# A change to a kernel

A Trainium2 kernel in raw Bass. Each change is traced through the code before it is run; then its result is given, and at the end why.

## The inputs

From the reference program:

~~~python
D_MODEL = 1024
BATCH = 1
SEQ = 512
DEPTH = 2
CTX_LEN = 256
GRID_W = 64
Q_BLOCK = 128
ROPE_THETA = 10000.0
EPS = 1e-6
F_GROUPS = 4
F_GROUP_DIM = 128
F_WIDTH = F_GROUPS * F_GROUP_DIM
MLA_HEADS = 8
MLA_Q_RANK = 256
MLA_KV_RANK = 256
MLA_NOPE_DIM = 64
MLA_ROPE_DIM = 32
MLA_QK_DIM = MLA_NOPE_DIM + MLA_ROPE_DIM
MLA_V_DIM = 64
MLA_WIDTH = MLA_HEADS * MLA_V_DIM
GQA_HEADS = 8
GQA_KV_HEADS = 2
GQA_GROUP = GQA_HEADS // GQA_KV_HEADS
GQA_HEAD_DIM = 64
GQA_WIDTH = GQA_HEADS * GQA_HEAD_DIM
GQA_KV_WIDTH = GQA_KV_HEADS * GQA_HEAD_DIM
N_BRANCHES = 3
D_FF = 4 * D_MODEL
N_MOD = 6
KV_COLS = MLA_KV_RANK + MLA_ROPE_DIM + 2 * GQA_KV_WIDTH
KV_SPLITS = (MLA_KV_RANK, MLA_KV_RANK + MLA_ROPE_DIM, MLA_KV_RANK + MLA_ROPE_DIM + GQA_KV_WIDTH)
REST_SPLITS = (F_WIDTH, F_WIDTH + MLA_Q_RANK, F_WIDTH + MLA_Q_RANK + GQA_WIDTH)
IN_COLS = KV_COLS + F_WIDTH + MLA_Q_RANK + GQA_WIDTH + N_BRANCHES * D_MODEL
HEAD_DIM = 64
N_A_LAYERS = DEPTH // 2
MEM_HEADS = 4
def setup_inputs(seed=0):
    out = dict(first_inputs(seed))
    for name, value in second_inputs(seed + 1).items():
        if name != "x":
            out[name + "_2"] = value
    return out
def setup_inputs(seed=0):
    import zlib
    import numpy as np
    out = dict(_drawn_inputs(seed))
    spreads = {}
    factors = {'ctx': 7.273,
     'b_ada': 4.072,
     'b_gate': 8.0,
     'mla_q_g': 8.0,
     'mla_kv_g': 8.0,
     'w_uq': 6.29,
     'w_uk': 6.879,
     'gqa_q_g': 8.0,
     'gqa_k_g': 8.0,
     'a_norm_2': 3.991,
     'a_q_norm_2': 8.0,
     'a_k_norm_2': 7.757,
     'a_lambda_q1_2': 3.689,
     'a_subln_2': 7.095,
     'kv_norm_2': 8.0,
     'b_norm_2': 8.0,
     'mem_norm_2': 8.0,
     'mem_q_norm_2': 8.0,
     'mem_k_norm_2': 8.0}
    for name, (base, spread) in spreads.items():
        noise = np.random.default_rng([zlib.crc32(name.encode()), seed]).standard_normal(out[name].shape)
        drawn = base * np.exp(spread * noise) if base else spread * noise
        out[name] = __import__('jax').numpy.asarray(drawn.astype(out[name].dtype))
    for name, factor in factors.items():
        out[name] = (out[name] * factor).astype(out[name].dtype)
    return out
~~~

## The kernel

This version passes the check below. Parts that the changes do not touch are left out, as marked.

~~~python
from collections import namedtuple
from contextlib import ExitStack, contextmanager
import itertools
from math import sqrt
import numpy as np
import concourse.bass as bass
from concourse import mybir
F32 = mybir.dt.float32
F32R = mybir.dt.float32r
I32 = mybir.dt.int32
ALU = mybir.AluOpType
ACT = mybir.ActivationFunctionType
AX_X = mybir.AxisListType.X
ds = bass.ds
P = 128
D = 1024
KD = D // P
S, M = 512, 256
T = S + M
XT, CT, NT = S // P, M // P, T // P
# ... lines 21 to 23 left out
NOPE, ROT, QK = 64, 32, 96
# ... lines 25 to 30 left out
GATE_COL = QG_COL + 512
# ... lines 32 to 35 left out
HEADS = 2 * H
SLOTS = 2
SLOT = 36 * P
CREDIT = 32
DH = 6
# ... lines 41 to 52 left out
        self.sem, self.n = sem, 0
class Chain:
    def __init__(self, sem):
        self.sem, self.base, self.k = sem, 0, 0
    def link(self, eng, ins):
        self.k += 1
        ins.then_inc(self.sem, 1)
        eng.wait_ge(self.sem, self.base + self.k)
# ... lines 61 to 75 left out
    shape = list(v.shape)
    shape[axis] = n
    return v.to_broadcast(shape)
def build(nc, A, out):
    ctx = ExitStack()
    with ctx:
        def sb(name, *shape, dt=F32):
            return ctx.enter_context(nc.sbuf_tensor(name, [P, *shape], dt))
        places = {}
# ... lines 85 to 87 left out
        def rounded_view(name, within, at, *shape):
            return nc.alloc_sbuf_tensor_at(name, [P, *shape], F32R, offset=places[within] + 4 * at)
        def signal(name):
            return Signal(ctx.enter_context(nc.semaphore(name)))
        @contextmanager
        def block(join=True):
# ... lines 94 to 96 left out
        X = placed("X", NT, D)
        HT = placed("HT", KD, T)
        ring = [placed(f"ring{s}", SLOT) for s in range(SLOTS)]
        U = placed("U", 34128)
# ... lines 101 to 103 left out
        bgate = sb("bgate", 2, 3 * KD)
# ... lines 105 to 107 left out
        cst = sb("cst", 4)
        pick = sb("pick", 2, 2)
        def view(at, *shape):
            n = int(np.prod(shape))
            v = U[:, at:at + n]
            if len(shape) == 2:
                return v.rearrange("p (a b) -> p a b", b=shape[1])
            if len(shape) == 3:
                return v.rearrange("p (a b c) -> p a b c", b=shape[1], c=shape[2])
            return v
        P1 = view(0, NT, GATE_COL)
        O = view(0, NT, D)
        MIX = view(0, KD, T)
        at_ot = NT * GATE_COL
        OT = view(at_ot, KD, T)
        DFT = X[:, 0:XT, :].rearrange("p t (a n) -> p (t a) n", n=S)
        at_ft = at_ot + KD * T
        FT = view(at_ft, 4, T)
        CTT = view(at_ft + 4 * T, 4, T)
        at_att = at_ft + 8 * T
# ... lines 128 to 133 left out
        ps = ctx.enter_context(nc.psum_tensor("ps", [P, 8, 512], F32))
        x_d = nc.dram_tensor("x_scratch", (P, XT, D), F32).ap()
        hi_d = nc.dram_tensor("hi_scratch", (P, KD, T), F32).ap()
        mod_d = nc.dram_tensor("mod_scratch", (DEPTH, 2, 6 * D), F32).ap()
        LO = [rounded_view(f"w_lo{s}", f"ring{s}", 0, SLOT) for s in range(SLOTS)]
        HT_LO = rounded_view("ht_lo", "HT", 0, KD, T)
        ring_full = [signal(f"ring_full{s}") for s in range(SLOTS)]
        mm_done = signal("mm_done")
        evac_done = signal("evac_done")
        act_done = signal("act_done")
# ... lines 144 to 166 left out
        c_loaded = signal("c_loaded")
        bias_loaded = signal("bias_loaded")
        sil_ready = signal("sil_ready")
        bias_turned = signal("bias_turned")
        mod_turned = signal("mod_turned")
# ... lines 172 to 177 stand in the diff
        p_split = signal("p_split")
        pv_done = signal("pv_done")
        m_ready = signal("m_ready")
        m_taken = signal("m_taken")
        n_ready = signal("n_ready")
# ... lines 183 to 189 left out
        o_taken = signal("o_taken")
# ... lines 191 to 200 left out
        w_rounded = [signal(f"w_rounded{s}") for s in range(SLOTS)]
        w_split = [signal(f"w_split{s}") for s in range(SLOTS)]
        late_full = signal("late_full")
        credited = [mm_done, evac_done, act_done, dve_done, xn_ready, scores_ready, o_done]
        dve_chain = Chain(ctx.enter_context(nc.semaphore("dve_chain")))
# ... lines 206 to 211 left out
        def slot(s, k, n, at=0):
# ... lines 213 to 217 left out
        def parts(hi_l, lo_l, hi_r, lo_r):
            return [(hi_l, hi_r), (hi_l, lo_r), (lo_l, hi_r)]
        def split_operand(src, hi, lo, n):
            with block() as b:
                @b.scalar
                def _(act):
                    for k in range(KD):
                        act.activation(hi[:, k, 0:n], src[:, k, 0:n], ACT.Copy).then_inc(act_done.sem, 1)
                @b.vector
                def _(dve):
                    for k in range(KD):
                        dve.wait_ge(act_done.sem, act_done.n + k + 1)
                        last = dve.tensor_tensor(lo[:, k, 0:n], src[:, k, 0:n], hi[:, k, 0:n].bitcast(F32), ALU.subtract)
                    dve_chain.link(dve, last)
            act_done.n += KD
        def weight_parts(s, hi, width, k, n0, n1):
            def of(v):
                return v[:, 0:v.shape[1] // width * width].rearrange("p (k n) -> p k n", n=width)[:, k, n0:n1]
            return of(hi[s]), of(LO[s])
        at_stream = [0]
        def first_loads(sp, wait):
            if at_stream[0] < len(streams):
                _, _, issue = streams[at_stream[0]]
                for s in range(SLOTS):
# ... lines 242 to 248 stand in the diff
                @b.sync
                def _(sp):
                    for i in range(n // 2 - 1):
                        for s in range(SLOTS):
                            if macs:
                                macs.sp(sp, i * 2 + s)
                            sp.wait_ge(mm_done.sem, i * (2 * G) + mm_done.n + (s + 1) * G)
                            for d in issue(sp, s, i * 2 + s + 2):
                                d.then_inc(ring_full[s].sem, 16)
                    def free(s):
                        if macs:
                            macs.sp(sp, n - 2 + s)
                        sp.wait_ge(mm_done.sem, mm_done.n + (n - 1 + s) * G)
                    if loads:
                        loads(sp, free)
# ... lines 264 to 266 left out
                def _(pe):
                    def body(i):
                        for s in range(SLOTS):
                            pe.wait_ge(ring_full[s].sem, i * (16 * parts) + ring_full[s].n + 16 * parts)
                            for g in range(G):
                                if ready and i == s == 0:
                                    ready(pe, g)
                                if between:
                                    between(pe, (i * 2 + s) * G + g)
# ... lines 276 to 287 stand in the diff
                                        last = pe.matmul(ps[0:lhsT.shape[1], bank, 0:cols], lhsT, rhs,
                                                         start=(k == 0), stop=(k == len(pairs) - 1))
                                last.then_inc(mm_done.sem, 1)
                    loop(n, body)
                evac(b, n)
                if split:
                    name, cols, hi, pieces, *more = split
                    scale = more[0] if more else (None, None)
                    cols = cols if isinstance(cols, tuple) else (cols, cols)
                    def splitter(eng):
                        def body(i):
                            for s in range(SLOTS):
                                if name[s] is None:
                                    continue
                                one = cst[:, 1:2].to_broadcast([P, cols[s] // pieces])
                                eng.wait_ge(ring_full[s].sem, i * (16 * parts) + ring_full[s].n + 16 * parts)
                                for q in range(pieces):
                                    piece = slice(q * cols[s] // pieces, (q + 1) * cols[s] // pieces)
                                    w, h = ring[s][:, piece], hi[s][:, piece]
                                    if scale[s] is not None:
# ... lines 308 to 310 left out
                                    if name[s] == "vector":
                                        eng.tensor_copy(h, w).then_inc(w_rounded[s].sem, 1)
                                    elif name[s] == "gpsimd":
                                        eng.tensor_tensor(h, w, one, ALU.mult).then_inc(w_rounded[s].sem, 1)
                                    eng.wait_ge(w_rounded[s].sem, i * pieces + (w_rounded[s].n + q + 1))
                                    eng.tensor_tensor(LO[s][:, piece], w, h.bitcast(F32),
                                                      ALU.subtract).then_inc(w_split[s].sem, 1)
# ... lines 318 to 334 left out
        def loop(n, body):
            for i in range(n // 2):
                body(i)
# ... lines 338 to 340 left out
        def start():
            with block(False) as b:
                @b.sync
                def _(sp):
# ... lines 345 to 348 left out
                    sp.dma_start(X[:, 0:XT, :], A["x"].rearrange("a (t p) d -> p (a t) d", p=P)).then_inc(x_loaded.sem, 16)
                    first_loads(sp, lambda s: None)
                    sp.dma_start(X[:, XT:NT, :], A["ctx"].rearrange("a (t p) d -> p (a t) d", p=P)).then_inc(ctx_loaded.sem, 16)
                    sp.dma_start(rope[:, :, :], A["rope"].rearrange("(t p) c -> p t c", p=P)).then_inc(loaded.sem, 16)
                @b.scalar
                def _(act):
                    cc = stat[:, 0:16].rearrange("p (k c) -> p k c", c=2)
                    with nc.allow_non_contiguous_dma("columns of the conditionings"):
                        act.dma_start(cc[:, :, 0:1], A["c"].rearrange("a (k p) -> p k a", p=P)).then_inc(c_loaded.sem, 16)
                        act.dma_start(cc[:, :, 1:2], A["c_ctx"].rearrange("(k p a) -> p k a", p=P, a=1)).then_inc(c_loaded.sem, 16)
                    act.wait_ge(c_loaded.sem, 32)
                    act.activation(stat[:, 16:32], stat[:, 0:16], ACT.Silu).then_inc(sil_ready.sem, 1)
                @b.gpsimd
                def _(pool):
                    for sg in credited:
                        pool.sem_inc(sg.sem, CREDIT)
                @b.vector
                def _(dve):
                    dve.memset(cst[:, 0:1], EPS)
                    dve.memset(cst[:, 1:2], 1.0)
                    for i in range(2):
                        for j in range(2):
                            dve.memset(pick[:, i, j:j + 1], 1.0 if i == j else 0.0)
# ... lines 372 to 374 left out
        def ada_first():
            with block(False) as b:
                @b.tensor
                def _(pe):
                    pe.wait_ge(bias_loaded.sem, 48)
                    for l in range(DEPTH):
                        last = pe.transpose(ps[:, 7, l * 6 * KD:(l + 1) * 6 * KD], BIAS[0:6 * KD, l, :],
                                            ident[0:6 * KD, 0:6 * KD])
                    last.then_inc(bias_turned.sem, 1)
                    pe.wait_ge(sil_ready.sem, 1)
                @b.vector
                def _(dve):
                    dve.wait_ge(bias_turned.sem, 1)
                    turned = ps[:, 7, 0:DEPTH * 6 * KD].rearrange("p (l j) -> p l j", l=DEPTH)
                    for c in range(2):
                        for part in range(6):
                            js = slice(part * KD, (part + 1) * KD)
                            last = dve.tensor_scalar(modc[:, :, js, c], turned[:, :, js], float(part % 3 == 1), None, ALU.add)
                    dve_chain.link(dve, last)
            def mms(s, g, d):
                return [(5 + d, 512, [(sil[:, k, :], slot(s, KD, 512)[:, k, :]) for k in range(KD)])]
            def evac(b, n):
                @b.vector
                def _(dve):
                    for c in range(n):
                        dve.wait_ge(mm_done.sem, mm_done.n + c + 1)
                        dve.tensor_copy(MODROW[:, c * 512:(c + 1) * 512], ps[0:2, 5 + c % 2, :]).then_inc(evac_done.sem, 1)
# ... lines 402 to 404 left out
                def _(pe):
                    pe.wait_ge(evac_done.sem, evac_done.n)
                    for j in range(2 * KD):
                        t = pe.transpose(ps[:, 7, 2 * j:2 * j + 2], MODROW[:, j * P:(j + 1) * P], ident[0:2, 0:2])
                    t.then_inc(mod_turned.sem, 1)
                @b.vector
                def _(dve):
                    dve.wait_ge(mod_turned.sem, 1)
                    m = modc[:, 0, 0:2 * KD, :]
                    dve.tensor_tensor(m, m, ps[:, 7, 0:4 * KD].rearrange("p (a b) -> p a b", b=2),
                                      ALU.add).then_inc(mod_ready.sem, 1)
        MAC_W = [view(30144 + i * 1024, 2, 512) for i in range(2)]
        MAC_ACC = view(32192, 2, 512)
        MAC_ROW = view(33216, 512)
        class Macs:
# ... lines 420 to 427 left out
            def unit(self, slot_index):
# ... lines 429 to 464 left out
            def pieces(self, dve, slot_index, q0, q1):
# ... lines 466 to 468 left out
                for q in range(q0, q1):
# ... lines 470 to 474 left out
                    for i in range(2):
                        for c in range(self.conds):
                            w, by, acc = MAC_W[q % 2][:, i, :], sil[:, 2 * q + i, c:c + 1], MAC_ACC[:, c, :]
                            if q == i == 0:
                                ins = dve.tensor_scalar(acc, w, by, None, ALU.mult)
                            else:
                                ins = dve.scalar_tensor_tensor(acc, w, by, acc, ALU.mult, ALU.add)
# ... lines 482 to 529 left out
        SHIFT = stat[:, 122:128]
# ... lines 531 to 624 left out
                def _(act):
                    for t in range(NT):
                        root(act, p, t, t)
# ... lines 628 to 631 left out
                def _(sp):
                    store_hi(sp, p)
                @b.tensor
                def _(pe):
                    for t in range(NT):
                        turn_tile(pe, p, t, XNS[:, t, :], 2 * (t % 2))
                @b.scalar
                def _(act):
                    act.wait_ge(mod_ready.sem, 1)
                    for t in range(NT):
                        place_tile(act, p, 0, 0, t, 2 * (t % 2))
                @b.gpsimd
                def _(pool):
                    for t in range(NT):
                        rest_tile(pool, p, t)
# ... lines 647 to 651 left out
        def project(nt, width, col, dst, join=True, ready=None, macs=None):
            def mms(s, g, d):
                tokens = slice(g * P, (g + 1) * P)
                return [(4 + d, width, [p for k in range(KD) for p in parts(HT_HI[:, k, tokens], HT_LO[:, k, tokens],
                                                                           *weight_parts(s, PROJECT_W, width, k, 0, width))])]
            def evac(b, n):
                @b.scalar
                def _(act):
                    def body(i):
                        for s in range(2):
                            for g in range(nt):
                                d = s * nt + g
                                act.wait_ge(mm_done.sem, i * (2 * nt) + mm_done.n + d + 1)
                                act.activation(dst[:, g, ds(i * (2 * width) + col + s * width, width)],
                                               ps[:, 4 + d % 4, 0:width], ACT.Copy).then_inc(evac_done.sem, 1)
                    loop(n, body)
# ... lines 668 to 690 left out
                def _(sp):
                    sp.wait_ge(hi_stored.sem, hi_stored.n)
# ... lines 693 to 822 left out
                def _(pe):
                    for n, (srcs, evs) in enumerate(jobs):
                        pe.wait_ge(evac_done.sem, evac_done.n + n - 3)
                        for i, src in enumerate(srcs):
                            w = src.shape[1]
                            last = pe.transpose(ps[0:w, 2 * (n % 4) + i // 4, (i % 4) * P:(i % 4 + 1) * P], src,
                                                ident[:, :])
                        last.then_inc(mm_done.sem, 1)
# ... lines 831 to 843 left out
                def _(sp):
                    for after, dram, sbuf in stores:
                        sp.wait_ge(evac_done.sem, evac_done.n + after + 1)
                        sp.dma_start(dram, sbuf).then_inc(tile_stored[after % 2].sem, 16)
                    if stores:
                        for i in range(2):
                            sp.wait_ge(tile_stored[i].sem, tile_stored[i].n + 16 * sum(a % 2 == i for a, _, _ in stores))
# ... lines 851 to 897 left out
                def _(sp):
                    sp.wait_ge(mm_done.sem, mm_done.n + len(groups))
                    for d in streams[at_stream[0]][2](sp, 0, 0):
                        d.then_inc(ring_full[0].sem, 16)
# ... lines 902 to 919 left out
                def _(pool):
                    kr = P1[:, 0:nt, KR_COL:KR_COL + ROT]
                    for h in range(H):
                        last = pool.tensor_copy(KF[:, 0:nt, h, NOPE:QK], kr)
                    last.then_inc(ones_ready.sem, 1)
# ... lines 925 to 940 left out
        PL = [rounded_view(f"p_lo{i}", "ring1", i * 512, 512) for i in range(PB - 1)] + [
            rounded_view(f"p_lo{PB - 1}", "U", at_pr + PB * 512, 512)]
        NM = view(at_pr + 3072, 2, NT)
        NMT = rounded_view("max_rows", "U", at_pr + 3072 + 16, P)
        RX = [P1[:, 2 * i:2 * i + 2, 0:256] for i in range(2)]
        RC = [view(at_pr + 2560 + i * 256, 1, 256) for i in range(2)]
# ... lines 947 to 953 left out
        def attend(l, nq):
# ... lines 955 to 1009 left out
            with block(False) as b:
# ... lines 1011 to 1020 left out
                def _(pe):
# ... lines 1022 to 1050 left out
                    def scores(g):
# ... lines 1052 to 1058 left out
                        for i in range(2 if j == 6 else 1):
# ... lines 1060 to 1065 left out
                            else:
                                pairs = [(kh[:, k], qh[:, q]), (kl[0:HD + 1, k], ql[0:HD + 1, q])]
# ... lines 1068 to 1112 left out
                def _(act):
                    def piece(h, i):
# ... lines 1115 to 1117 left out
                        for what, tiles, at in piece_parts(h, i):
                            c0, c1 = tiles[0] * P, (tiles[-1] + 1) * P
# ... lines 1120 to 1136 left out
                    def inverse_sums(h, part):
                        r = h % 2 * HD
                        ones = slice(HD - r, P - r)
                        bank, rec, n = ((5 + h % 2, RX, S), (7, RC, M))[part]
# ... lines 1141 to 1146 left out
                    for n, (kind, h, i) in enumerate(prologue):
                        if kind == "piece":
                            piece(h, i)
                        if (t := value_tile(n)) is not None:
                            past(act, mm_done, v_mm, t + 1)
                            act.activation(VF[:, t, :], ps[:, 5 + t % 3, :], ACT.Copy).then_inc(evac_done.sem, 1)
# ... lines 1153 to 1159 left out
                def _(dve):
                    def piece_rest(h, i):
# ... lines 1162 to 1169 left out
                        for what, tiles, at in piece_parts(h, i):
                            c0, c1 = tiles[0] * P, (tiles[-1] + 1) * P
# ... lines 1172 to 1195 left out
                    def output(h, part):
                        r = h % 2 * HD
                        v, ones = slice(r, r + HD), slice(HD - r, P - r)
                        bank, rec, c0, c1 = ((5 + h % 2, RX, 0, S), (7, RC, S, T))[part]
# ... lines 1200 to 1204 left out
                        if part == ctx:
                            last.then_inc(o_taken.sem, 1)
# ... lines 1207 to 1225 left out
                    dve.wait_ge(o_taken.sem, o_0 + HEADS)
                @b.gpsimd
                def _(pool):
                    def rest(g):
# ... lines 1230 to 1235 left out
                        pool.tensor_tensor(PL[g % PB][:, :], PF[g % PB], PH[g % PB][:, :].bitcast(F32),
                                           ALU.subtract).then_inc(p_split.sem, 1)
                    def head_values(h, part):
# ... lines 1239 to 1242 left out
                        cols = slice(0, HD) if p == 0 else slice(HD, P)
# ... lines 1244 to 1248 left out
                        else:
                            pool.wait_ge(v_rounded.sem, vr_0 + n + 1)
                            pool.tensor_tensor(VB[p][:, :, cols], src, VA[p][:, :, cols].bitcast(F32),
                                               ALU.subtract).then_inc(v_split.sem, 1)
# ... lines 1253 to 1262 left out
            for sg in (st_ready, p_ready, p_split, pv_done):
# ... lines 1264 to 1268 left out
            for sg in (n_ready, n_taken, o_taken):
                sg.n += HEADS
            row_loaded.n += 16 * HEADS
            for sg in (j_ready, j_rounded, j_split):
                sg.n += piece_at[HEADS]
            for sg in (v_rounded, v_split):
                sg.n += values_at[HEADS]
            for sg in (mm_done, evac_done):
# ... lines 1277 to 1297 stand in the diff
                d = [sp.dma_start(w[:, br * KD:(br + 1) * KD, :],
                                  rows(A["w_in"][l])[:, :, ds(load * P + GATE_COL + br * D, P)]) for br in range(3)]
                d += [sp.dma_start(w[:, 24 + br * 4:28 + br * 4, :], rows(A[n][l], 4)[:, :, ds(load * P, P)])
                      for br, n in enumerate(("w_fo", "w_mo", "w_go"))]
                return d
# ... lines 1303 to 1359 stand in the diff
                    sp.dma_start(G_ROWS[:, who, :], mod_d[l, who, 2 * D:3 * D].partition_broadcast(P)).then_inc(g_loaded.sem, 16)
                sp.dma_start(WO1, rows(A["w_o"][l])[:, :, 512:1024]).then_inc(wo_loaded.sem, 16)
                for i, name in enumerate(("ln1_g", "ln1_b")):
                    sp.dma_start(GB_ROWS[:, i, :], A[name][l].partition_broadcast(P)).then_inc(gb_loaded.sem, 16)
                w1_chunk(sp, l, 1, 0)
                macs.sp(sp, KD)
# ... lines 1366 to 1376 stand in the diff
        TIMES = ALPHA * ALPHA
        def wo_bank(l, t):
            return 4 + 2 * (t % 2 if l else 1 - t % 2)
        def mix_xn(l, t):
            return XN if t < 3 - l else view(at_att + 4096 + t % 2 * D + D, D)
# ... lines 1382 to 1385 left out
        def mix_norm(l, nq, G, macs):
            order = ([(0, 0), (0, 1), (1, 0), (1, 1)] if l else [(0, 0), (1, 0), (0, 1), (1, 1)]) + [(t, h) for t in range(2, nq) for h in range(2)]
            place = {th: i for i, th in enumerate(order)}
            second = place[0, 1]
            late = mix_late(l).values()
            mixed, mixed_now = evac_done, evac_done.n
            p = tile_pass(nq, 2 * nq)
            wo_done, wo_taken = z_ready, z_taken
            with block(False) as b:
                @b.tensor
                def _(pe):
# ... lines 1397 to 1403 stand in the diff
                            pe.wait_ge(wo_loaded.sem, wo_loaded.n + 16)
                        if i == 2:
                            macs.pe(pe, KD - 1)
                            macs.all_taken(pe)
# ... lines 1408 to 1410 left out
                        for k in range(KD):
                            last = pe.matmul(ps[:, wo_bank(l, t) + h, :], MIX[:, k, t * P:(t + 1) * P], w[:, k, :],
# ... lines 1413 to 1417 left out
                def _(dve):
                    def residual(t, h):
                        i = place[t, h]
                        x = X[:, t, h * 512:(h + 1) * 512]
# ... lines 1422 to 1426 left out
                        dve.scalar_tensor_tensor(x, x, ALPHA, SUMS[:, h, :], ALU.mult, ALU.add).then_inc(wo_taken.sem, 1)
                        return i
                    def norms(t, i):
                        dve.wait_ge(wo_taken.sem, wo_taken.n + i + 1)
                        spread(dve, p, t, EPS, 2 * t)
                        if t == 0:
                            dve.wait_ge(gb_scaled.sem, gb_scaled.n + 2)
                        gain_bias(dve, t)
                        spread(dve, p, t, TIMES * EPS, 2 * t + 1)
# ... lines 1436 to 1442 stand in the diff
                        macs.take(dve, KD - 1)
                        norms(0, residual(0, 1))
                    else:
                        i = residual(0, 1)
                        macs.take(dve, KD - 1)
# ... lines 1448 to 1453 stand in the diff
                @b.scalar
                def _(act):
                    act.wait_ge(mixed.sem, mixed_now)
                    act.wait_ge(ring_full[1].sem, ring_full[1].n + 16)
                    for q in range(W_PIECES // 2):
                        two = slice(q * 2 * WN // W_PIECES, (q + 1) * 2 * WN // W_PIECES)
                        act.activation(W_HI[1][:, two], ring[1][:, two], ACT.Copy).then_inc(w_rounded[1].sem, 1)
                    for t in range(nq):
                        if t == 2:
                            macs.all_taken(act)
# ... lines 1464 to 1470 left out
                        act.activation(mix_xn(l, t), X[:, t, :], ACT.Identity, scale=RSTD[:, t:t + 1],
                                       bias=SHIFT[:, t:t + 1]).then_inc(xn_ready.sem, 1)
                @b.gpsimd
                def _(pool):
# ... lines 1475 to 1477 left out
                    for q in range(W_PIECES):
                        piece = slice(q * WN // W_PIECES, (q + 1) * WN // W_PIECES)
                        pool.wait_ge(w_rounded[1].sem, w_rounded[1].n + q // 2 + 1)
                        last = pool.tensor_tensor(W_LO[1][:, piece], ring[1][:, piece], W_HI[1][:, piece].bitcast(F32),
                                                  ALU.subtract)
                    last.then_inc(w_split[1].sem, 1)
# ... lines 1484 to 1498 left out
        CH = 4
        CHUNKS = DFF // (CH * P)
        WN = KD * CH * P
        W_PIECES = 8
# ... lines 1503 to 1510 left out
        def w1_chunk(sp, l, s, c):
            sp.dma_start(slot(s, KD, CH * P), rows(A["w1"][l])[:, :, c * CH * P:(c + 1) * CH * P]).then_inc(ring_full[s].sem, 16)
        def w2_chunk(sp, l, s, c, halves=1):
            n = CH // halves
            for i in range(halves):
                first = (c * CH + i * n) * P
                sp.dma_start(slot(s, n, D, i * n * D), A["w2"][l][first:first + n * P, :].rearrange(
                    "(k p) n -> p k n", k=n)).then_inc((late_full if i else ring_full[s]).sem, 16)
        def mlp(l, nq, mix, wo_done_at):
            halves = [(0, 512), (512, T)] if nq == NT else [(0, 512)]
            nh = len(halves)
            first_halves = [(c, c + 256) for c in range(0, nq * P, 256)]
            G, Z = CH * nh, 2 * nq
# ... lines 1524 to 1530 left out
            rounded, split = w_rounded, w_split
# ... lines 1532 to 1548 left out
            with block(False) as b:
                @b.sync
                def _(sp):
                    sp.wait_ge(z_ready.sem, wo_done_at)
                    w1_chunk(sp, l, W1, 1)
                    sp.wait_ge(ht_ready.sem, mix.ht + nq)
# ... lines 1555 to 1571 left out
                if more:
# ... lines 1573 to 1575 left out
                    def _(sp):
                        sp.dma_start(x_d, X[:, 0:XT, :]).then_inc(x_stored.sem, 16)
                @b.tensor
                def _(pe):
# ... lines 1580 to 1599 left out
                    def products(z, c, s, tiles, start, stop):
                        t, h = z // 2, z % 2
                        pairs = [pair for k in tiles for pair in parts(
# ... lines 1603 to 1643 left out
                def _(act):
                    def relu(c, g):
                        c0, c1 = halves_of(c)[g // CH]
# ... lines 1647 to 1755 left out
                def _(pool):
                    for t in late.values():
                        rest_tile(pool, mix, t)
                    for n, t in enumerate(mem):
                        rest_tile(pool, p, t, n)
                    for t in range(nq):
                        rest_tile(pool, p, t, first + t)
# ... lines 1763 to 1897 left out
            def mms(s, g, d):
                return [(d, S, [p for k in range(KD) for p in parts(
                    *weight_parts(s, w_hi, tiles * P, k, g * P, (g + 1) * P), part_of(src[0], k, slice(0, S)), part_of(src[1], k, slice(0, S)))])]
# ... lines 1901 to 1914 left out
                    def _(pool):
                        for g in range(2 * tiles):
                            pool.wait_ge(evac_done.sem, evac_done.n + g + 1)
                            pool.tensor_tensor(lo[:, g, :], dst[:, g, :], hi[g][:, :].bitcast(F32), ALU.subtract)
# ... lines 1919 to 2018 left out
                    def _(sp):
                        first_loads(sp, lambda i: sp.wait_ge(mm_done.sem, mm_done.n + (i + 1) * XT))
                    @b.scalar
                    def _(act):
                        self.round(act, 1)
# ... lines 2024 to 2822 left out
                def _(act):
                    entry.place(act, XT + 1)
                @b.gpsimd
                def _(pool):
                    for t in range(XT, NT):
                        entry.rest(pool, t)
# ... lines 2829 to 2841 left out
                def _(act):
                    for s in range(2):
                        for g in range(4):
                            act.wait_ge(mm_done.sem, mm_done.n + s * 4 + g + 1)
                            dst = QM2[:, g, :] if s else MK[1][:, g % 2, g // 2 * 256:g // 2 * 256 + 256]
                            act.activation(dst, ps[:, g, 0:256], ACT.Copy).then_inc(evac_done.sem, 1)
# ... lines 2848 to 2860 left out
                def _(dve):
                    dve.wait_ge(evac_done.sem, evac_done.n)
                    norms.squares(dve, range(2))
                    norms.means(dve)
                    norms.normed(dve)
                    norms.gained(dve)
                    dve.sem_inc(heads_normed.sem, 1)
# ... lines 2868 to 2873 left out
                def _(act):
                    act.wait_ge(ring_full[0].sem, ring_full[0].n + 16)
                    for q in range(4):
                        piece = slice(q * tiles * 2 * P, (q + 1) * tiles * 2 * P)
                        act.activation(w_hi[0][:, piece], ring[0][:, piece], ACT.Copy).then_inc(w_rounded[0].sem, 1)
# ... lines 2879 to 2921 left out
            def _(sp):
                sp.dma_start(out.rearrange("a (t p) d -> p (a t) d", p=P), X[:, 0:XT, :]).then_inc(stored.sem, 16)
                sp.wait_ge(stored.sem, stored.n + 16)
# ... lines 2925 to 2963 left out
~~~

## The check

Each version is built for the chip and then run in the instruction-level simulator with its race detector on. The run must end, and the outputs must be finite and agree with the reference within bounds. A version can fail by a data race, a semaphore race, a deadlock, NaN or inf, wrong values, a read of memory that it has not written, or a refusal by the build. The simulator fills memory that was never written with NaN and refuses most reads of bytes that still belong to an earlier tile.

## Change 1, to the kernel above

~~~diff
--- before.py
+++ after.py
@@ -172,6 +172,9 @@
         mod_ready = signal("mod_ready")
         x_stored = signal("x_stored")
         x_back = signal("x_back")
+        x_first = signal("x_first")
+        ot_rounded = signal("ot_rounded")
+        ot_split = signal("ot_split")
         st_ready = signal("st_ready")
         p_ready = signal("p_ready")
         p_rounded = signal("p_rounded")
@@ -242,7 +245,7 @@
                     wait(s)
                     for d in issue(sp, s, s):
                         d.then_inc(ring_full[s].sem, 16)
-        def gemm(G, mms, evac, depth, split=None, join=True, ready=None, loads=None, macs=None, behind=None, between=None):
+        def gemm(G, mms, evac, depth, split=None, join=True, ready=None, loads=None, macs=None, behind=None, between=None, pieced=None):
             n, parts, issue = streams[at_stream[0]]
             at_stream[0] += 1
             with block(join) as b:
@@ -276,12 +279,13 @@
                                 if macs and g == (2 if G == 3 else 1):
                                     macs.pe(pe, i * 2 + s - 1)
                                 pe.wait_ge(evac_done.sem, i * (2 * G) + evac_done.n + s * G + g + 1 - depth)
-                                for m, (bank, cols, pairs) in enumerate(mms(s, g, (s * G + g) % depth)):
+                                unit = (i * 2 + s,) if pieced else ()
+                                for m, (bank, cols, pairs) in enumerate(mms(s, g, (s * G + g) % depth, *unit)):
                                     for k, (lhsT, rhs) in enumerate(pairs):
                                         piece = None
-                                        if split and split[3] == 6 and m == 0 and k in (0, 12) and g < 3:
-                                            piece = 2 * g + k // 12
-                                        elif split and split[3] == 4 and g == 0 and k % 6 == 0:
+                                        if pieced:
+                                            pieced(pe, i * 2 + s, g, m, k)
+                                        if split and g == 0 and k % 6 == 0:
                                             piece = k // 6
                                         if piece is not None:
                                             pe.wait_ge(w_split[s].sem, i * split[3] + (w_split[s].n + piece + 1))
@@ -1277,21 +1281,25 @@
                 sg.n += NT
             r_ready.n += HEADS * (1 + ctx)
             hi_back.n += 64
-        SIG = [view(KD * T + 24 * P + i * 512, 512) for i in range(3)]
-        ACC = view(at_att + KD * T, 512)
+        OT_HI = rounded_view("ot_hi", "X", 0, KD, T)
+        OT_LO = rounded_view("ot_lo", "U", at_ot, KD, T)
+        SIG = view(at_att + KD * T, 512), view(at_att + KD * T + 512, 256)
+        at_y = KD * T + 24 * P
+        Y_W = [[[rounded_view(f"y_w_hi{s}{i}_{at}", "U", at, n * P) for at, n in places] for i, places in enumerate(of)]
+               for s, of in enumerate((([(at_y, 4)], [(at_y + 4 * P, 4)]),
+                                       ([(at_y + 8 * P, 4)], [(at_y + 12 * P, 1), (33728, 3)])))]
         GATE_HT = rounded_view("gate_ht_hi", "U", at_att, KD, T)
         GATE_W = [rounded_view(f"gate_w_hi{s}", "U", at, 24 * P) for s, at in enumerate((KD * T, at_ft + 4 * T))]
         def hi_again(sp, k):
             sp.dma_start(GATE_HT[:, k:k + 2, :].bitcast(F32), hi_d[:, k:k + 2, :]).then_inc(hi_back.sem, 16)
-        def x_again(l, nq):
-            sp = nc.sync
+        def x_again(sp, l):
+            x = A["x"].rearrange("a (t p) d -> p (a t) d", p=P) if l == 0 else x_d
+            sp.dma_start(X[:, 0:2, :], x[:, 0:2]).then_inc(x_first.sem, 16)
+            sp.dma_start(X[:, 2:XT, :], x[:, 2:XT]).then_inc(x_back.sem, 16)
             if l == 0:
-                sp.dma_start(X[:, 0:XT, :], A["x"].rearrange("a (t p) d -> p (a t) d", p=P)).then_inc(x_back.sem, 16)
                 sp.dma_start(X[:, XT:NT, :], A["ctx"].rearrange("a (t p) d -> p (a t) d", p=P)).then_inc(x_back.sem, 16)
-                x_back.n += 32
-            else:
-                sp.dma_start(X[:, 0:XT, :], x_d).then_inc(x_back.sem, 16)
-                x_back.n += 16
+            x_first.n += 16
+            x_back.n += 16 if l else 32
         def gates_issue(l):
             def issue(sp, s, load):
                 w = slot(s, 36, P)
@@ -1303,57 +1311,113 @@
             return issue
         def gated(l, nq, macs):
             halves = [(0, 512), (512, T)] if nq == NT else [(0, 512)]
-            G = 3 * len(halves)
-            ins = [lambda k, c: FT[:, k, c[0]:c[1]], lambda k, c: OT[:, k, c[0]:c[1]],
-                   lambda k, c: OT[:, 4 + k, c[0]:c[1]]]
-            def mms(s, g, d):
-                br, c = g % 3, halves[g // 3]
+            G, N, H2 = 3 * len(halves), KD, 2 * KD
+            PIECES = 8
+            def order(u):
+                if u < N - 1:
+                    return [(br, c) for c in halves for br in range(3)]
+                return [(br, c) for c in halves for br in (1, 2)] + [(0, c) for c in halves]
+            def pieces_of(u):
+                return [(br, what) for br in ((0, 1, 2) if u < N - 1 else (1, 2, 0)) for what in (0, 1, "y")
+                        if br or what != "y"]
+            def columns_of(br, what):
+                return slice((24 + 4 * br) * P, (28 + 4 * br) * P) if what == "y" else slice((2 * br + what) * 4 * P,
+                                                                                            (2 * br + what + 1) * 4 * P)
+            def parts_of(s, br, what):
+                cols = columns_of(br, what)
+                if what != "y":
+                    return [(cols, GATE_W[s][:, cols])]
+                at, out = cols.start, []
+                for hi in Y_W[s][br - 1]:
+                    out.append((slice(at, at + hi.shape[1]), hi[:, :]))
+                    at += hi.shape[1]
+                return out
+            def y_weights(s, br, k):
+                for cols, hi in parts_of(s, br, "y"):
+                    at = columns_of(br, "y").start + k * P - cols.start
+                    if 0 <= at < hi.shape[1]:
+                        return hi[:, at:at + P], LO[s][:, cols.start + at:cols.start + at + P]
+            def mms(s, g, d, u):
+                br, c = order(u)[g]
                 w, n = slot(s, 36, P), c[1] - c[0]
                 gates = [p for k in range(KD) for p in parts(*weight_parts(s, GATE_W, P, br * KD + k, 0, P),
                                                              GATE_HT[:, k, c[0]:c[1]], HT_LO[:, k, c[0]:c[1]])]
-                return [(2 * br, n, gates),
-                        (2 * br + 1, n, [(w[:, 24 + br * 4 + k, :], ins[br](k, c)) for k in range(4)])]
+                if br == 0:
+                    out = [(w[:, 24 + k, :], FT[:, k, c[0]:c[1]]) for k in range(4)]
+                else:
+                    out = [p for k in range(4) for p in parts(*y_weights(s, br, k),
+                                                              OT_HI[:, (br - 1) * 4 + k, c[0]:c[1]],
+                                                              OT_LO[:, (br - 1) * 4 + k, c[0]:c[1]])]
+                return [(2 * d, n, gates), (2 * d + 1, n, out)]
+            def pieced(pe, u, g, m, k):
+                br, c = order(u)[g]
+                if c != halves[0]:
+                    return
+                what = k // 12 if m == 0 and k in (0, 12) else "y" if m and br and k == 0 else None
+                if what is not None:
+                    s = u % 2
+                    pe.wait_ge(w_split[s].sem, w_split[s].n + u // 2 * PIECES + pieces_of(u).index((br, what)) + 1)
             def evac(b, n):
                 @b.scalar
                 def _(act):
-                    def body(i):
-                        for s in range(2):
-                            for g in range(G):
-                                br, (c0, c1) = g % 3, halves[g // 3]
-                                act.wait_ge(mm_done.sem, i * (2 * G) + mm_done.n + s * G + g + 1)
-                                act.activation(SIG[br][:, 0:c1 - c0], ps[:, 2 * br, 0:c1 - c0], ACT.Sigmoid,
-                                               bias=bgate[:, g // 3, ds(i * 2 + s + br * KD, 1)]).then_inc(act_done.sem, 1)
-                    loop(n, body)
+                    act.wait_ge(pv_done.sem, pv_done.n)
+                    for j in range(KD):
+                        act.wait_ge(o_taken.sem, o_taken.n - H2 + 2 * j + 2)
+                        act.activation(OT_HI[:, j, 0:nq * P], OT[:, j, 0:nq * P], ACT.Copy).then_inc(ot_rounded.sem, 1)
+                    for u in range(n):
+                        for g, (br, (c0, c1)) in enumerate(order(u)):
+                            act.wait_ge(mm_done.sem, mm_done.n + u * G + g + 1)
+                            act.wait_ge(evac_done.sem, evac_done.n + u * G + g)
+                            act.activation(SIG[c0 // 512][:, 0:c1 - c0], ps[:, 2 * (g % 3), 0:c1 - c0], ACT.Sigmoid,
+                                           bias=bgate[:, 0, ds(u + br * KD, 1)]).then_inc(act_done.sem, 1)
+                @b.gpsimd
+                def _(pool):
+                    one = cst[:, 1:2].to_broadcast([P, 4 * P])
+                    for u in range(n):
+                        s = u % 2
+                        pool.wait_ge(ring_full[s].sem, ring_full[s].n + (u // 2 + 1) * 16 * 6)
+                        for q, (br, what) in enumerate(pieces_of(u)):
+                            for cols, hi in parts_of(s, br, what):
+                                last = pool.tensor_tensor(hi, ring[s][:, cols], one[:, 0:hi.shape[1]], ALU.mult)
+                            last.then_inc(w_rounded[s].sem, 1)
+                            pool.wait_ge(w_rounded[s].sem, w_rounded[s].n + u // 2 * PIECES + q + 1)
+                            for cols, hi in parts_of(s, br, what):
+                                last = pool.tensor_tensor(LO[s][:, cols], ring[s][:, cols], hi.bitcast(F32), ALU.subtract)
+                            last.then_inc(w_split[s].sem, 1)
                 @b.vector
                 def _(dve):
-                    for i in range(n // 2):
-                        for s in range(2):
-                            for g in range(G):
-                                br, (c0, c1) = g % 3, halves[g // 3]
-                                dve.wait_ge(act_done.sem, i * (2 * G) + act_done.n + s * G + g + 1)
-                                y, sig = ps[:, 2 * br + 1, 0:c1 - c0], SIG[br][:, 0:c1 - c0]
-                                acc = ACC[:, 0:c1 - c0]
-                                mix = MIX[:, ds(i * 2 + s, 1), c0:c1].rearrange("p a b -> p (a b)")
-                                if br == 0:
-                                    dve.wait_ge(evac_done.sem, i * (2 * G) + evac_done.n + s * G + g)
-                                    dve.tensor_tensor(acc, sig, y, ALU.mult).then_inc(evac_done.sem, 1)
-                                else:
-                                    dve_chain.link(dve, dve.tensor_tensor(sig, sig, y, ALU.mult))
-                                    dve.wait_ge(evac_done.sem, i * (2 * G) + evac_done.n + s * G + g)
-                                    dve.tensor_tensor(acc if br == 1 else mix, acc, sig, ALU.add).then_inc(evac_done.sem, 1)
-                                if g == 1:
-                                    macs.take(dve, i * 2 + s - 1)
-                                    macs.pieces(dve, i * 2 + s, 0, 2)
-                                if g == 2:
-                                    macs.pieces(dve, i * 2 + s, 2, 4)
+                    for j in range(KD):
+                        dve.wait_ge(ot_rounded.sem, ot_rounded.n + j + 1)
+                        dve.tensor_tensor(OT_LO[:, j, 0:nq * P], OT[:, j, 0:nq * P], OT_HI[:, j, 0:nq * P].bitcast(F32),
+                                          ALU.subtract).then_inc(ot_split.sem, 1)
+                    for u in range(n):
+                        begun = set()
+                        for g, (br, (c0, c1)) in enumerate(order(u)):
+                            dve.wait_ge(act_done.sem, act_done.n + u * G + g + 1)
+                            gate, y = SIG[c0 // 512][:, 0:c1 - c0], ps[:, 2 * (g % 3) + 1, 0:c1 - c0]
+                            mix = MIX[:, u, c0:c1]
+                            if c0 in begun:
+                                dve_chain.link(dve, dve.tensor_tensor(gate, gate, y, ALU.mult))
+                                dve.wait_ge(evac_done.sem, evac_done.n + u * G + g)
+                                dve.tensor_tensor(mix, mix, gate, ALU.add).then_inc(evac_done.sem, 1)
+                            else:
+                                dve.tensor_tensor(mix, gate, y, ALU.mult).then_inc(evac_done.sem, 1)
+                            begun.add(c0)
+                            if g == 1:
+                                macs.take(dve, u - 1)
+                                macs.pieces(dve, u, 0, 2)
+                            if g == 2:
+                                macs.pieces(dve, u, 2, 4)
             def ready(pe, g):
                 if g == 0:
                     pe.wait_ge(hi_back.sem, hi_back.n)
-                if g == 1:
-                    pe.wait_ge(o_taken.sem, o_taken.n)
+                if g in (1, 2):
+                    pe.wait_ge(ot_split.sem, ot_split.n + 4 * g)
             def loads(sp, free):
                 free(0)
                 sp.dma_start(slot(0, KD, 512), rows(A["w_o"][l])[:, :, 0:512]).then_inc(ring_full[0].sem, 16)
+                sp.wait_ge(mm_done.sem, mm_done.n + N * G - len(halves))
+                x_again(sp, l)
                 free(1)
                 sp.wait_ge(mac_stored.sem, 16 * (macs.row_base + 2))
                 for who in range(2):
@@ -1366,11 +1430,15 @@
             nc.sync.wait_ge(pv_done.sem, pv_done.n)
             for d in streams[at_stream[0]][2](nc.sync, 1, 1):
                 d.then_inc(ring_full[1].sem, 16)
-            x_again(l, nq)
             nc.sync.wait_ge(o_taken.sem, o_taken.n)
             nc.gpsimd.wait_ge(j_ready.sem, j_ready.n)
-            gemm(G, mms, evac, 3, (("gpsimd", "gpsimd"), 24 * P, GATE_W, 6), False, ready, loads, macs)
+            gemm(G, mms, evac, 3, None, False, ready, loads, macs, pieced=pieced)
             act_done.n += KD * G
+            for sg in (ot_rounded, ot_split):
+                sg.n += KD
+            for s in range(SLOTS):
+                w_rounded[s].n += PIECES * N // 2
+                w_split[s].n += PIECES * N // 2
             return G
         WO1 = view(at_att, KD, 512)
         SUMS = view(at_att + 4096, 2, 512)
@@ -1397,7 +1465,7 @@
                     for i, (t, h) in enumerate(order):
                         if i == 0:
                             pe.wait_ge(ring_full[0].sem, ring_full[0].n + 16)
-                            pe.wait_ge(mixed.sem, mixed_now - G + 3)
+                            pe.wait_ge(mixed.sem, mixed_now - G // 3 + 1)
                         if i == 1:
                             pe.wait_ge(mixed.sem, mixed_now)
                         if i == second:
@@ -1436,7 +1504,7 @@
                         dve.tensor_scalar(SHIFT[:, t:t + 1], MV[:, t, 0:1], RSTD[:, t:t + 1], -1.0, ALU.mult,
                                           ALU.mult).then_inc(scales_ready.sem, 1)
                     dve.wait_ge(g_loaded.sem, g_loaded.n + 32)
-                    dve.wait_ge(x_back.sem, x_back.n)
+                    dve.wait_ge(x_first.sem, x_first.n)
                     residual(0, 0)
                     if l == 0:
                         residual(1, 0)
@@ -1448,6 +1516,7 @@
                         norms(0, i)
                         residual(1, 0)
                     norms(1, residual(1, 1))
+                    dve.wait_ge(x_back.sem, x_back.n)
                     for t in range(2, nq):
                         residual(t, 0)
                         norms(t, residual(t, 1))
~~~

### Trace

1. The hunks, in order.
   - New semaphores `x_first`, `ot_rounded`, `ot_split`.
   - `gemm` gains `pieced`; `mms` gets a unit index; the 6-piece waits on `w_split` go.
   - `OT_HI` lies over X, `OT_LO` over OT; `SIG` moves within U and `Y_W` is new; `ACC` goes.
   - `x_again` is split over `x_first` and `x_back` and moves into `loads`.
   - `gated` gets a new group order, three-term products for branches 1 and 2, a pool splitter with 8 pieces, and accumulation in MIX. The bias index becomes `bgate[:, 0, ...]`.
   - `mix_norm` changes its `mixed` wait and its X waits.

2. Space in U, in floats. GATE_COL is 544+512+256+512 = 1824, so `at_ot` = 10944, `at_ft` = 17088 and `at_att` = 23232. `GATE_W[0]` is 6144..9216 and `GATE_W[1]` is 20160..23232. `Y_W` takes 9216..10880 and 33728..34112. GATE_HT ends at 29376; SIG is 29376..29888 and 29888..30144; MAC_W starts at 30144 and MAC_ROW ends at 33728. U ends at 34128, so the new views are disjoint from the live gate buffers. OT_HI needs 8*768 = 6144 floats, exactly the size of X.

3. Does the comprehension variable `places` spoil `rounded_view`? A comprehension variable has its own scope, so the function still sees the dictionary. The names carry s, i and at, and are unique.

4. OT split. Scalar waits for `pv_done.n`, then `o_taken.n - 16 + 2j + 2`; j=0 needs two heads and j=7 all 16. Each pair fills 128 partitions. Vector waits for `ot_rounded` and writes `OT_LO` over OT element for element. Vector finished its outputs beforehand with `dve.wait_ge(o_taken.sem, o_0 + HEADS)`. PE waits for 4 at g=1 and 8 at g=2, which covers k 0..3 and 4..7. These waits also cover banks 2 to 5, which attention may still have been reading. This closes.

5. Piece counts. Unit 0 has (0,0),(0,1),(1,0),(1,1),(1,y),(2,0),(2,1),(2,y): 8. Unit 7 starts with branches 1 and 2 and ends with branch 0: still 8. The PE wait is `w_split + u//2*8 + index + 1`; unit 4 starts from 16. Each slot gains 32 over 4 units, which is `PIECES * N // 2`. The wait applies only to the first half, which each branch meets before its second half. Branch 0's output weights, columns 24P..28P, are not split, so LO leaves them intact. The pool rewrites hi buffers at u+2 only after the slot's reload, issued behind `mm_done` of unit u.

6. PSUM and SIG. G is 6 or 3, so d equals g%3 and banks 2d, 2d+1 agree for all engines. Depth 3 protects the banks. Scalar waits for `evac_done + u*G + g` before writing SIG, so the previous vector read is over. MIX read-modify-write waits for the same count. Vector has one PSUM operand per instruction.

7. Can `loads` deadlock? It waits for `mm_done.n + 8*G - len(halves)` before `free(1)` issues `macs.sp(7)`. With G=6, four groups of unit 7 must finish. If vector blocks at g=1 in `macs.pieces(7)`, evacuations 0 and 1 are complete. PE group 3 needs one evacuation of that unit, so groups 0..3 finish and sync proceeds. With G=3 two groups suffice. This closes as far as the printed lines show.

8. X reload. The last `len(halves)` groups are branch 0 and read FT, not OT_HI, so X is free. `x_first` covers tiles 0 and 1, and `x_back` is waited for before tile 2. In `mix_norm`, the count is `mixed_now - G//3 + 1`: one below the end at G=6, where (0,h0) is complete, and the end itself at G=3.

9. In layer 1, OT_HI for j=7 reaches float 7*768+512 = 5888, so X tiles 4 and 5 are overwritten and not reloaded. Whether later code reads them as context is in omitted lines; this stays open.

10. Bias index. Formerly the second half used `bgate[:, 1]`; now both halves use row 0. The loading of bgate is omitted. If the rows differ, context gates change; if they are copies, nothing does. This also stays open.

11. Who used 33728..34112 before? Attention has `RC = [view(at_pr + 2560 + i * 256, 1, 256)]` and `NMT` at `at_pr + 3088`, 128 floats. U's 34128 matches `at_pr + 3216` exactly, giving `at_pr` = 30912. That inference puts RC[1] at 33728..33984 and NMT at 34000..34128, so both overlap the tail of `Y_W[1][1]`.

12. Is that tail free when pool writes it? NMT is read by sync's DMAs into the rows of the score matmuls, which precede `pv_done`. RC is different: scalar writes reciprocals of context sums from bank 7 after the PV products, and vector reads them in `output(h, ctx)` before `o_taken`. With 16 heads the last head, 15, would use RC[1] if indexed by parity; the exact index line is omitted.

13. What does pool wait for? Outside the block it has only `nc.gpsimd.wait_ge(j_ready...)`. Unit 0 needs ring_full[0]. Unit 1 needs ring_full[1]+96, whose DMA sync issues after `pv_done.n`, ahead of `nc.sync.wait_ge(o_taken...)`. Its other waits are on its own `w_rounded`. None gives an order after the last `o_taken`. The old SIG/ACC in gated were written by scalar and vector, and the MAC buffers come behind sync's `o_taken` wait, so this exposure is new. In time, 15 pieces come first, but elapsed time is not an ordering.

14. Forecast. The arithmetic, the banks, the piece counts and the sync chain hold. The weak place is pool's unit 1 write at 33728 against layer 0's last context reciprocals, which only `pv_done` precedes. It would be met before the value risks in steps 9 and 10. It rests on the inferred address and omitted index, so a pass remains quite possible; the likeliest failure is an unordered access.

Verdict before the run: it fails with a data race (chance of passing: 50 in 100).

### Result

The version failed with a data race.

~~~text
RaceCondition: Single-core race (core 0)
WRITE(y_w_hi11_33728_86) without proper synchronization with prior op READ(U) which is DVE instruction #560, but this WRITE is only synchronized with DVE instructions through #555.
Prior Instruction I-5416 : DVE TensorScalarPtr wait:S[dve_chain]>=183 out=[dt.float32@U_set+2217920:[[34128, 64], [1, 256]]] in=[dt.float32@ps_set+3584:[[4096, 64], [1, 256]], 2, dt.float32@U_set+33728:[[34128, 64], [1, 256]]] op0=AluOpType.subtract reverse0=False op1=AluOpType.mult reverse1=False apply_transpose=False is_tensor_scalar_addr=False is_scalar_tensor_tensor=True is_tensor_tensor_scan=False negate_second_output=False  update:S[dve_chain]++1
Current Instruction I-7824 :  PL TensorTensor out=[dt.float32r@y_w_hi11_33728_86_set:[[384, 128], [1, 384]]] in=[dt.float32@ring1_set+4224:[[4608, 128], [1, 384]], dt.float32@cst_set+1:[[4, 128], [0, 384]]] op=AluOpType.mult  update:S[w_rounded1]++1
~~~

## Trying a fix

Steps 11 to 13 found this. I-7824 is the pool's write of `y_w_hi11_33728_86` from `ring1`. DVE #560 reads the same floats, `RC[1]`, and the pool is ordered only through #555. Unit 1 has to wait for the last `o_taken`; unit 0 touches no `RC`.

~~~diff
--- before.py
+++ after.py
@@ -1377,4 +1377,6 @@
                         s = u % 2
                         pool.wait_ge(ring_full[s].sem, ring_full[s].n + (u // 2 + 1) * 16 * 6)
+                        if u == 1:
+                            pool.wait_ge(o_taken.sem, o_taken.n)
                         for q, (br, what) in enumerate(pieces_of(u)):
                             for cols, hi in parts_of(s, br, what):
~~~

The last context output increments `o_taken` after the reads of `RC[1]`, so the full count orders them before the pool's first write at 33728. Vector's outputs need nothing from unit 1, so no cycle arises, and no count or address changes. The risk is a second fault that the race hid: row 0 of `bgate` for the context half, or `OT_HI` over X tiles 4 and 5 in layer 1. Both rest on omitted lines, so a pass is somewhat likelier than not. Chance of passing: 70 in 100.

The patched version passed the check.

The run confirms that the added wait removes the race and that no second fault fails this check; the patched version was not run on a chip. It cures the fault, since pool's reuse now follows vector's last output. It gives up a possible overlap of the first seven pieces of unit 1 with those outputs: only piece `(2, "y")` reaches 33728, so a wait just before it would also do.

## Why change 1 failed

The rule is that engines are ordered only by semaphores; it comes from the Trainium skill's big-picture page. A wait orders a reuse only if its count follows the last read or write of the old contents, and `pv_done` counts PV products, not vector's normalisation.

Before the change the printed buffers of `gated` ended by 33728, where MAC_ROW ends, so none of them reached `RC[1]` at 33728..33984. `MAC_ROW`, 33216..33728, does overlap `RC[0]`, 33472..33728, in both versions; the lines that fill it are left out, and the message does not concern it.

A chip has the same unordered reuse and could scale head outputs by weight bits. Fifteen earlier pieces make it less likely in time; not run.

The trace in hindsight. The forecast was right, and for the reported cause. Step 13 decided it. Step 11's inference `at_pr` = 30912 fits, since the message reads U at 33728; step 12's guessed parity index fits the message's partitions. The count of 15 earlier pieces is right: 8 of unit 0 and 7 of unit 1.

Steps 9 and 10 rested on left-out lines; the patched version keeps both the unreloaded X tiles 4 and 5 and `bgate[:, 0, ...]`, and passes, so neither fails this check. The deadlock doubt of step 7 and the piece counts of step 5 are settled the same way.

To carry over. When a change gives an engine a new view over a shared arena, list the earlier tenants of those bytes by address and find, on that engine's own queue, a wait that follows their last reader or writer, directly or through another engine or a DMA; accesses by that same engine need their own check. A load that waits only for `pv_done` does not cover vector's later reads.
